# A change to a kernel

A Trainium2 kernel in raw Bass. Each change is traced through the code before it is run; then its result is given, and at the end why.

## The inputs

From the reference program:

~~~python
D_MODEL = 2048
BATCH = 1
SEQ = 256
DEPTH = 1
MEM_LEN = 256
N_BRANCH = 4
MIX_WIDTH = D_MODEL // 4
NSA_HEAD_DIM = 64
NSA_HEADS = MIX_WIDTH // NSA_HEAD_DIM
NSA_KV_GROUPS = 2
NSA_GQA = NSA_HEADS // NSA_KV_GROUPS
NSA_N_BRANCH = 3
NSA_CMP_LEN = 32
NSA_CMP_STRIDE = 16
NSA_SEL_BLOCK = 64
NSA_N_SEL = 16
NSA_WINDOW = 512
NSA_Q_BLOCK = 128
NSA_FORCE_SCORE = 1e6
HGRN_HEAD_DIM = 128
HGRN_HEADS = MIX_WIDTH // HGRN_HEAD_DIM
HGRN_CHUNK = 64
HGRN_F_MIN = 1e-6
POOL_WINDOWS = (2, 4, 8, 16)
POOL_GROUPS = 4
POOL_GROUP_DIM = MIX_WIDTH // POOL_GROUPS
SG_CHUNK = 128
SG_HEADS = 4
SG_HEAD_DIM = MIX_WIDTH // SG_HEADS
X_HEADS = 4
X_HEAD_DIM = 128
X_WIDTH = X_HEADS * X_HEAD_DIM
D_FF = 5632
CONV_WIDTH = 3
LN_EPS = 1e-5
NEG_INF = -1e30
DEEPNORM_ALPHA = (2 * DEPTH) ** 0.25
DEEPNORM_BETA = (8 * DEPTH) ** -0.25
W_IN_COLS = sum(IN_SPLITS)
N_MEM = 256
MLSTM_WIDTH = D_MODEL // 2
MLSTM_HEADS = 4
MLSTM_HEAD_DIM = MLSTM_WIDTH // MLSTM_HEADS
MLSTM_CHUNK = 64
def setup_inputs(seed=0):
    out = dict(first_inputs(seed))
    for name, value in second_inputs(seed + 1).items():
        if name != "x":
            out[name + "_2"] = value
    return out
def setup_inputs(seed=0):
    import zlib
    import numpy as np
    out = dict(_drawn_inputs(seed))
    spreads = {}
    factors = {'nsa_cmp_pos': 2.89,
     'hgrn_norm_g': 6.471,
     'pool_scale': 4.862,
     'sg_ln_g': 8.0,
     'sg_ln_b': 8.0,
     'sg_b': 5.568,
     'mem_ln_g': 8.0,
     'mem_ln_b': 7.231,
     'ffn_conv_b': 8.0,
     'conv_b_2': 8.0,
     'mh_g_2': 8.0,
     'rel_bias_2': 3.138}
    for name, (base, spread) in spreads.items():
        noise = np.random.default_rng([zlib.crc32(name.encode()), seed]).standard_normal(out[name].shape)
        drawn = base * np.exp(spread * noise) if base else spread * noise
        out[name] = jnp.asarray(drawn.astype(out[name].dtype))
    for name, factor in factors.items():
        out[name] = (out[name] * factor).astype(out[name].dtype)
    return out
~~~

## The kernel

This version passes the check below. Parts that the changes do not touch are left out, as marked.

~~~python
import itertools
from contextlib import ExitStack, contextmanager
import numpy as np
import concourse.bass as bass
from concourse import mybir
F32 = mybir.dt.float32
F32R = mybir.dt.float32r
ALU = mybir.AluOpType
ACT = mybir.ActivationFunctionType
AX = mybir.AxisListType.X
P = 128
T = 256
NT = T // P
D = 2048
DC = D // P
CB = 4
UNIT = CB * P
SLOTS = 4
NB = D // UNIT
FF = 5632
FC = FF // P
FB = FF // UNIT
# ... lines 23 to 29 left out
NCMP = 15
REL = 32
SKEW = 384
# ... lines 33 to 44 stand in the diff
          "queries", "heads"]
NARROW_AT = {name: 4 * n for n, name in enumerate(NARROW)}
GATE_UNIT = BASE["gates2"] + CB
LSTM_FILL = [(4, 3, 3, 3, 3), (4, 2, 2, 2, 2)]
F_BLOCK = [("F", s * P, P, 0, s * T) for s in range(CB)]
# ... lines 50 to 52 left out
def part_of(unit):
    if BASE["nsa_kv"] + CB <= unit < BASE["xmem"]:
# ... lines 55 to 67 left out
def shape_tables():
# ... lines 69 to 76 left out
    end = 16 * np.arange(16) + 31
# ... lines 78 to 87 left out
    mult = ((dist >= 0) & (dist <= 128)) * 1.0 + ((dist >= 0) & (dist % 4 == 0)) + ((dist >= 0) & (dist % 16 == 0))
# ... lines 89 to 97 left out
    at, n = {}, 0
    for k, v in parts.items():
        at[k] = (n, n + v.shape[1])
        n += v.shape[1]
    return at, np.concatenate(list(parts.values()), 1).astype(np.float32)
class Walk:
    def __init__(self):
        self.n, self.off = {}, {}
    def at(self, key, k=1):
        self.n[key] = self.n.get(key, 0) + k
        return self.n[key] + self.off.get(key, 0)
    def now(self, key):
        return self.n.get(key, 0) + self.off.get(key, 0)
    @contextmanager
    def loop(self, i, first, times, per):
        begin = dict(self.n)
        self.off = {k: (i - first) * v for k, v in per.items()}
        yield
        for k in set(self.n) | set(per):
            assert self.n.get(k, 0) - begin.get(k, 0) == per.get(k, 0), (k, self.n.get(k, 0) - begin.get(k, 0))
            self.n[k] = begin.get(k, 0) + per.get(k, 0) * times
        self.off = {}
# ... lines 120 to 122 left out
        self.first, self.end, self.blocks = BASE[first], BASE[end], blocks
# ... lines 124 to 130 left out
    def place(self, unit):
        n = self.complete(unit)
        return n, unit - self.first - (self.ends[n] - UNITS_OF[self.blocks[n][0]])
def narrow_blocks(tile):
    return [("N", tile[:, 0:2, :]), ("N", tile[:, 2:4, :])]
def two_blocks(nc, a, tables, out):
    tab_at, _ = shape_tables()
    ctx = ExitStack()
    with ctx:
        def place(name, at, shape, dt=F32):
            n = int(np.prod(shape[1:])) * 4
            assert at + n <= 229344, (name, at + n)
            return nc.alloc_sbuf_tensor_at(name, shape, dt, offset=at)
        def sem(name):
            return ctx.enter_context(nc.semaphore(name))
        KB = 1024
        W0 = 16512
        wraw = place("wraw", W0, [P, SLOTS, CB, UNIT])
        whi = place("whi", W0 + 32 * KB, [P, SLOTS, CB, UNIT], F32R)
        wlo = place("wlo", W0 + 64 * KB, [P, SLOTS, CB, UNIT], F32R)
        A0 = W0 + 96 * KB
        act_hl = place("act_hl", A0, [P, DC, 2, T], F32R)
        act_h, act_l = act_hl[:, :, 0, :], act_hl[:, :, 1, :]
        x_again = place("x_again", A0 + 16 * KB, [P, NB, NT, UNIT])
        X0 = A0 + 32 * KB
# ... lines 156 to 158 left out
        Y1 = X0 + 32 * KB
# ... lines 160 to 165 left out
        ident, tri, ones = (core[:, P * j:P * j + P] for j in range(3))
        prow = place("prow", Y1 + 26 * KB, [P, ROW_TILES, P])
        mem2 = place("mem2", Y1, [P, DC, T])
# ... lines 169 to 175 stand in the diff
        n_kv = place("n_kv", Y1 + 4 * KB, [P, 4, T])
        n_v = place("n_v", Y1 + 8 * KB, [P, 2, NT, P])
        n_s = place("n_s", Y1 + 10 * KB, [P, 4, T])
# ... lines 179 to 228 left out
        d_in = [[place(f"d{x}{g}", at + 4 * j * KB, [P, 4, T] if x != "v" else [P, NT, MIX]) for j, x in enumerate("qkv")]
                for g, at in ((0, X0), (1, Y1 + 16 * KB))]
        d_s = place("d_s", Y1, [P, 4, T])
        d_pt = place("d_pt", Y1 + 4 * KB, [P, NT, 4 * P])
        d_bias = [place(f"d_bias{g}", at, [P, 4, T]) for g, at in enumerate((Y1 + 8 * KB, Z0 + 12 * KB))]
        d_tab = place("d_tab", Y1 + 12 * KB, [P, 2, T])
        f_h = [place(f"f_h{j}", at, [P, CB, T], F32R) for j, at in ((0, Y1 + 12 * KB), (1, A0))]
        f_l = [place(f"f_l{j}", at, [P, CB, T], F32R) for j, at in ((0, Y1 + 24 * KB), (1, A0 + 4 * KB))]
# ... lines 237 to 242 stand in the diff
        l_tab = place("l_tab", Y1 + 18 * KB, [P, 2 * P])
        l_s = place("l_s", Y1 + 19 * KB, [P, 2, T])
# ... lines 245 to 260 left out
        ps = ctx.enter_context(nc.psum_tensor("ps", [P, 8 * 512], F32))
# ... lines 262 to 265 left out
        CROSS_TURN_AT = ((PT_, 0), (1024, 1536))
        FLIP_AT = (PT_, PO, PC)
        key_dram = nc.dram_tensor("key_dram", [P, 4 * T], F32)
# ... lines 269 to 274 stand in the diff
        first_high = sem("first_high")
        first_low = sem("first_low")
        pos_in = sem("pos_in")
        hi_done = sem("hi_done")
        lo_done = sem("lo_done")
        unit_done = sem("unit_done")
# ... lines 281 to 314 left out
        conv_done = sem("conv_done")
        silu_done = sem("silu_done")
        half_saved = sem("half_saved")
# ... lines 318 to 323 stand in the diff
        sums_read = sem("sums_read")
        tile_done = sem("tile_done")
        answer_ready = sem("answer_ready")
# ... lines 327 to 334 left out
            sizes = [8 if x in APART else 4 for x in WHOLE]
            at = WHOLE.index(name)
            return sum(sizes[:at]) + (sizes[at] if n is None else n)
# ... lines 338 to 343 stand in the diff
            return act_hl if high is act_h else alt_hl.rearrange("p two k t -> p k two t")
        def wide(ap, n):
            return ap.unsqueeze(2).to_broadcast([ap.shape[0], ap.shape[1], n])
# ... lines 347 to 357 left out
        def rows(w, r0, c0, cols=UNIT):
            return w[r0:r0 + UNIT, c0:c0 + cols].rearrange("(k p) n -> p k n", p=P)
# ... lines 360 to 374 left out
        block = ctx.enter_context(nc.Block())
        @block.sync
        def _(sp):
            w = Walk()
            def load(src, cols=UNIT, chunks=CB):
                g = w.at("unit")
                slot = (w.n["unit"] - 1) % SLOTS
                if w.n["unit"] > SLOTS:
                    sp.wait_ge(lo_done, g - SLOTS)
                sp.dma_start(wraw[:, slot, 0:chunks, 0:cols], src).then_inc(loaded[slot], 16)
            def column(mat, c0, cols=UNIT, k=D, r0=0):
                for u in range(k // UNIT):
                    load(rows(mat, r0 + u * UNIT, c0, cols), cols)
            def narrow_unit(index):
                g = w.at("unit")
                slot = (w.n["unit"] - 1) % SLOTS
                sp.wait_ge(lo_done, g - SLOTS)
                sp.dma_start(wraw[:, slot].rearrange("p k n -> p (k n)"),
                             a["narrow_units"][bass.ds(index, 1)].rearrange("one p n -> p (one n)")).then_inc(loaded[slot], 16)
# ... lines 394 to 436 left out
            def ffn(gate, gate_c, up, up_c, down):
                with sp.Fori(0, FB) as i, w.loop(i, 0, FB, {"unit": 8}):
                    for mat, c0 in ((gate, gate_c), (up, up_c)):
                        for u in range(4):
                            load(mat[u * UNIT:(u + 1) * UNIT, bass.ds(i * UNIT + c0, UNIT)]
                                 .rearrange("(k p) n -> p k n", p=P))
                with sp.Fori(0, FB) as i, w.loop(i, 0, FB, {"unit": 4}):
                    for cb in range(NB):
                        load(down[bass.ds(i * UNIT, UNIT), cb * UNIT:(cb + 1) * UNIT]
                             .rearrange("(k p) n -> p k n", p=P))
            sp.wait_ge(unit_done, BASE["merge"])
# ... lines 448 to 467 left out
            sp.wait_ge(piece_ready, pieces("mixed2"))
# ... lines 469 to 473 left out
            with sp.Fori(1, 4) as i, w.loop(i, 1, 3, {"unit": 12}):
                for name in ("xk_2", "xv_2", "xq_2"):
                    mat = a[name][0]
                    for u in range(4):
                        if name == "xv_2":
                            load(mat[u * UNIT:(u + 1) * UNIT, bass.ds(i * UNIT, UNIT)]
# ... lines 480 to 482 left out
            for units in ((0, 1, 2), (3,)):
                for cb in range(2):
                    for u in units:
# ... lines 486 to 492 stand in the diff
                    sp.wait_ge(answer_ready, NB * h + q + 1)
                    sp.dma_start(out[0, h * P:h * P + P, q * UNIT:(q + 1) * UNIT], tok[:, q, h, :]).then_inc(out_done, 16)
            sp.wait_ge(out_done, 16 * NT * NB)
        @block.scalar
        def _(act):
            w = Walk()
            def hi(n):
                for _ in range(n):
                    g = w.at("unit")
                    slot = (w.n["unit"] - 1) % SLOTS
                    act.wait_ge(loaded[slot], w.at(f"slot{slot}", 16))
                    if w.n["unit"] > SLOTS:
                        act.wait_ge(unit_done, g - SLOTS)
                    k, c = part_of(w.n["unit"] - 1)
                    act.activation(whi[:, slot, k, c], wraw[:, slot, k, c], ACT.Copy).then_inc(hi_done, 1)
            def hi_first():
                slot = w.at("unit") - 1
                for half in range(2):
                    act.wait_ge(first_half[slot][half], 16)
# ... lines 512 to 514 left out
                    x.then_inc(hi_done if half else first_high, 1)
            def hi_by_pairs(n):
                for _ in range(n):
# ... lines 518 to 521 left out
                    x.then_inc(hi_done, 1)
# ... lines 523 to 530 left out
            def save_turned(dst, src):
                act.wait_ge(turned, w.at("turned"))
                act.activation(dst, src, ACT.Copy).then_inc(turned_saved, 1)
            def gains_for(name):
                act.dma_start(gain_t[name][:, :], norm_w[name][0].partition_broadcast(P)).then_inc(gains_in, 16)
                act.dma_start(bias_t[name][:, :], norm_w[name][1].partition_broadcast(P)).then_inc(gains_in, 16)
            def high(dst, q, bank):
                act.wait_ge(flipped, w.at("flipped"))
                act.activation(dst[:, 4 * q:4 * q + 4, :], ps[:, bank:bank + 1024].rearrange("p (s t) -> p s t", s=4),
                               ACT.Copy).then_inc(high_ready, 1)
# ... lines 541 to 546 left out
            def side(q):
# ... lines 548 to 689 left out
            def ffn(ahead, following):
                per = {"unit": 8, "silu": 1, **{f"slot{s}": 32 for s in range(4)}}
                def save_half(dst, bank, done):
                    act.wait_ge(unit_done, done)
                    x = ps[:, bank:bank + 2048].rearrange("p (s two t) -> p s two t", s=CB, two=2)
                    act.activation(dst[:, :, :], x[:, :, 1, :], ACT.Copy).then_inc(half_saved, 1)
                with act.Fori(0, FB) as i, w.loop(i, 0, FB, per):
                    begun = w.now("unit") - 4
                    hi(4)
                    save_half(f_g, 0, begun + 4)
                    hi(2)
                    n = w.at("silu")
                    act.wait_ge(conv_done, n + 1)
                    act.activation(f_a[:, :, :], f_a[:, :, :], ACT.Silu).then_inc(silu_done, 1)
                    hi(2)
                    save_half(f_b, 2048, begun + 8)
                with act.Fori(0, FB - 3) as i, w.loop(i, 0, FB - 3, {"unit": 4, **{f"slot{s}": 16 for s in range(4)}}):
                    hi(4)
                act.wait_ge(hidden_ready, w.at("hidden", FB) - FB + 4)
                gains_for(following)
                if following == "x3":
                    small(b_hot[:, :], tab("hot")[0:REL, :])
                    small(b_rel[:, :], a["rel_bias_2"])
                hi(8)
                hi(ahead)
# ... lines 715 to 728 left out
            both = ps[:, 0:2048].rearrange("p (s two t) -> p s two t", s=CB, two=2)
# ... lines 730 to 768 left out
            for g in range(2):
# ... lines 770 to 774 left out
                q, k, _, o = l_in[g]
# ... lines 776 to 832 left out
                if head < 3:
                    hi(5)
            act.wait_ge(piece_ready, pieces("xb"))
# ... lines 836 to 842 stand in the diff
        @block.tensor
        def _(pe):
            w = Walk()
            def products(parts, units, hi, lo, bank, chunk=0, fresh=True, last=True, first_of=None,
                         begin=0, turning=None):
                for u in range(begin, units):
# ... lines 849 to 856 left out
                    pe.wait_ge(lo_done, n)
                    for k in range(CB):
                        begun = set()
                        for kind, c, width, h, at in parts:
# ... lines 861 to 864 left out
                            for n, (wt, op) in enumerate(((whi, hi), (whi, lo), (wlo, hi))):
                                wk = wt[:, slot, k, c:c + width]
                                if kind == "F":
                                    x = op[:, kc, :]
                                    o = ps[0:width, bank + at:bank + at + T]
                                    ins = pe.matmul(o, wk, x, start=first and n == 0, stop=stop and n == 2,
                                                    skip_group_check=True)
                                else:
                                    x = op[:, kc, h * P:h * P + P]
                                    o = ps[:, bank + at:bank + at + width]
                                    ins = pe.matmul(o, x, wk, start=first and n == 0, stop=stop and n == 2,
                                                    skip_group_check=True)
                    ins.then_inc(unit_done, 1)
            def halved_products(bank, hi, lo, first_of):
                for u in range(IN_HALVES):
# ... lines 880 to 882 left out
                    for half in range(2):
                        chunks = range(2 * half, 2 * half + 2)
                        pe.wait_ge(hi_done if half else first_high, n)
# ... lines 886 to 890 left out
                        pe.wait_ge(lo_done if half else first_low, n)
# ... lines 892 to 941 left out
            def column(parts=F_BLOCK, units=4, hi=act_h, lo=act_l, first_of=None, chunk=0, last=True, turning=None):
                b = w.at("block")
                if FIRST_GATE < b - 2 <= FIRST_GATE + 4 * NB:
                    pe.wait_ge(gate_done, b - 2 - FIRST_GATE)
                elif w.n["block"] > 2:
                    pe.wait_ge(block_saved, b - 2)
                products(parts, units, hi, lo, ((w.n["block"] - 1) % 2) * 1024, first_of=first_of, chunk=chunk,
                         last=last, turning=turning)
            def gate_columns():
# ... lines 951 to 955 left out
                for kc in range(DC):
                    for n, (wt, op) in enumerate(((whi, act_h), (whi, act_l), (wlo, act_h))):
                        ins = mm(ps[0:GATE_COLS, bank:bank + T], wt[:, slot, 0, kc * GATE_COLS:(kc + 1) * GATE_COLS],
# ... lines 959 to 977 left out
            def mm(o, left, right, start, stop):
                return pe.matmul(o, left, right, start=start, stop=stop, skip_group_check=True)
            def turn(o, src, n=P):
                k = src.shape[0]
                return pe.matmul(o, src, ident[0:k, 0:k], start=True, stop=True, is_transpose=True, skip_group_check=True)
# ... lines 983 to 1147 left out
            def last_column(name, hi, lo):
# ... lines 1149 to 1151 left out
                for u in range(3):
                    pe.wait_ge(lo_done, first + u)
                    x = tile_unit(first + u, 0, hi, lo, PC, CB * (u + 1), False, u == 2)
                x.then_inc(tile_done, 1)
                for u in range(3):
# ... lines 1157 to 1159 left out
                    tile_unit(w.at("unit"), 1, hi, lo, PC, CB * (u + 1), False, u == 2).then_inc(unit_done, 1)
# ... lines 1161 to 1164 left out
            def gate_apart(name):
                base = w.now("unit")
                both = [ps[:, s * UNIT:(s + 1) * UNIT].rearrange("p (x t) -> p x t", x=2) for s in range(CB)]
                for u in range(4):
# ... lines 1169 to 1171 left out
                    pe.wait_ge(hi_done, base + u + 1)
# ... lines 1173 to 1177 left out
                for u in range(4):
# ... lines 1179 to 1181 left out
                    pe.wait_ge(lo_done, w.at("unit"))
                    slot = (base + u) % SLOTS
                    for k in range(CB):
                        for s in range(CB):
                            mm(both[s][:, :, P:T], whi[:, slot, k, s * P:s * P + P], act_hl[:, CB * u + k, :, P:T], False, False)
# ... lines 1187 to 1192 stand in the diff
                    w.at("conv")
                    if first:
                        gate_apart(first_of)
                    else:
                        double(0, 4, act_hl)
# ... lines 1198 to 1210 stand in the diff
                        products(T_BLOCK, 1, f_h[parity], f_l[parity], cb * 1024, fresh=fresh, last=last)
                piece(True, False, 0)
                with pe.Fori(0, FB // 2 - 1) as i, w.loop(i, 0, FB // 2 - 1, {"unit": 8, "hidden": 2}):
                    piece(False, False, 1)
                    piece(False, False, 0)
                piece(False, False, 1)
                if not by_tiles:
                    piece(False, True, 0)
                    return
                pe.wait_ge(hidden_ready, w.at("hidden"))
                for h in range(NT):
                    for cb in range(NB):
                        unit = w.now("unit") - NB + cb + 1 if h else w.at("unit")
                        pe.wait_ge(lo_done, unit)
                        slot = (unit - 1) % SLOTS
                        for k in range(CB):
                            for n, (wt, op) in enumerate(((whi, f_h[0]), (whi, f_l[0]), (wlo, f_h[0]))):
                                x = mm(ps[:, cb * 1024 + h * UNIT:cb * 1024 + h * UNIT + UNIT], op[:, k, h * P:h * P + P],
                                       wt[:, slot, k, :], False, k == CB - 1 and n == 2)
                        x.then_inc(unit_done if h else tile_done, 1)
# ... lines 1231 to 1254 left out
            pe.wait_ge(lo_done, values + 4)
            tile_unit(values + 4, 0, alt_h, alt_l, PC, 3 * CB, False, True).then_inc(tile_done, 1)
            tile_unit(w.at("unit"), 1, alt_h, alt_l, PC, 3 * CB, False, True).then_inc(unit_done, 1)
# ... lines 1258 to 1271 left out
            tile_unit(w.now("unit") + 1, 0, alt_h, alt_l, bank, 0, True, True)
            pe.wait_ge(operand, after("xa1"))
            tile_unit(w.at("unit"), 1, alt_h, alt_l, bank, 0, True, True).then_inc(unit_done, 1)
# ... lines 1275 to 1288 left out
                        tile_unit(w.at("unit"), h, alt_h, alt_l, at[c], 0, True, True).then_inc(unit_done, 1)
# ... lines 1290 to 1310 left out
            for g in range(2):
                q, k, v, _ = l_in[g]
# ... lines 1313 to 1341 left out
            for g in range(2):
# ... lines 1343 to 1346 left out
                for qt in range(NT):
# ... lines 1348 to 1362 left out
                    else:
                        last = w.now("unit") + 1
# ... lines 1365 to 1377 left out
                tile_unit(w.at("unit"), 1, alt_h, alt_l, cb * 1024, 3 * CB, False, True).then_inc(unit_done, 1)
# ... lines 1379 to 1383 left out
            for head in range(4):
# ... lines 1385 to 1421 left out
                if head < 3:
                    column(T_BLOCK)
                    narrow_column(alt_h)
            column(T_BLOCK, units=3, first_of="xb", last=False)
            for cb in range(2):
                products(T_BLOCK, 4, act_h, act_l, (bank + cb * 1024) % 2048, begin=3, first_of="xb")
            column(T_BLOCK)
# ... lines 1429 to 1434 stand in the diff
            told = [0]
            def lo(n):
                for _ in range(n):
                    g = w.at("rounded")
                    slot = (w.n["rounded"] - 1) % SLOTS
                    dve.wait_ge(hi_done, g)
                    k, c = part_of(w.n["rounded"] - 1)
                    dve.tensor_tensor(wlo[:, slot, k, c], wraw[:, slot, k, c], whi[:, slot, k, c].bitcast(F32),
                                      ALU.subtract).then_inc(lo_done, 1)
            def lo_first():
                slot = w.at("rounded") - 1
                for half in range(2):
                    dve.wait_ge(hi_done if half else first_high, slot + 1)
# ... lines 1448 to 1451 left out
                    x.then_inc(lo_done if half else first_low, 1)
            def lo_by_pairs(n):
                for _ in range(n):
                    slot = w.at("rounded") - 1
                    dve.wait_ge(hi_done, slot + 1)
# ... lines 1457 to 1459 left out
                    x.then_inc(lo_done, 1)
            def lo_to(unit):
                lo(max(0, unit - w.n.get("rounded", 0)))
            def link(ins):
                ins.then_inc(dve_step, 1)
                dve.wait_ge(dve_step, w.at("step"))
            def tell(name, ins):
                told[0] += 1
                assert after(name) == told[0], name
                ins.then_inc(operand, 1)
                dve.wait_ge(operand, told[0])
            ahead = [0]
            def to_act(ins):
                ins.then_inc(shifted, 1)
# ... lines 1474 to 1478 left out
            def to_pe(ins):
                ins.then_inc(left_ready, 1)
# ... lines 1481 to 1485 left out
            def tt(dst, x, y, op):
                return dve.tensor_tensor(dst, x, y, op)
# ... lines 1488 to 1512 left out
            def two(x):
# ... lines 1514 to 1753 left out
            for l in range(8):
# ... lines 1755 to 1758 left out
                last = pv[:, :, 0, h - 1:h].to_broadcast([P, 512 // h, h])
# ... lines 1760 to 1858 left out
            def ffn(conv):
# ... lines 1860 to 1862 left out
                def whole(dst, side, bank):
                    dve.wait_ge(half_saved, w.at("half"))
                    x = ps[:, bank:bank + 2048].rearrange("p (s two t) -> p s two t", s=CB, two=2)
                    return tt(dst[:, :, :], x[:, :, 0, :], side[:, :, :], ALU.add)
                def gate_up(i, between=None):
# ... lines 1868 to 1957 left out
            both = ps[:, 0:2048].rearrange("p (s two t) -> p s two t", s=CB, two=2)
# ... lines 1959 to 2062 left out
            for g in range(2):
                q, k, _, o = l_in[g]
# ... lines 2065 to 2223 left out
            tile_low("x5", act_h, act_l, 0)
            tile_low("x5", act_h, act_l, 1)
            tile_normal("x5", 0, (3,))
            dve.wait_ge(unit_done, w.at("unit", 4))
            w.at("block")
# ... lines 2229 to 2235 stand in the diff
                    if h:
                        dve.wait_ge(unit_done, w.now("unit") - 3 + cb)
# ... lines 2238 to 2240 left out
                    link(dve.scalar_tensor_tensor(tok[:, cb, h, :], tok[:, cb, h, :], ALPHA, ps[:, o:o + UNIT], ALU.mult, ALU.add))
                    link(dve.bn_stats(bst[:, h, 6 * cb:6 * cb + 6], tok[:, cb, h, :]))
                link(dve.bn_aggr(mv[:, h, :], bst[:, h, :]))
                to_act(dve.tensor_scalar(rstd[:, h:h + 1], mv[:, h, 1:2], EPS, None, ALU.add))
                link(dve.reciprocal(rstd[:, h:h + 1], rstd[:, h:h + 1]))
                dve.wait_ge(gains_in, gains_loaded("y"))
                for q in range(NB):
                    c, t = slice(q * UNIT, (q + 1) * UNIT), tok[:, q, h, :]
                    link(dve.scalar_tensor_tensor(t, t, mv[:, h, 0:1], gain_t["y"][:, c], ALU.subtract, ALU.mult))
                    dve.scalar_tensor_tensor(t, t, rstd[:, h:h + 1], bias_t["y"][:, c], ALU.mult, ALU.add).then_inc(answer_ready, 1)
            assert w.n["unit"] == UNITS
            assert w.n["rounded"] == UNITS
def kernel(**inputs):
# ... lines 2254 to 2261 left out
    _, table = shape_tables()
# ... lines 2263 to 2288 left out
~~~

## The check

Each version is built for the chip and then run in the instruction-level simulator with its race detector on. The run must end, and the outputs must be finite and agree with the reference within bounds. A version can fail by a data race, a semaphore race, a deadlock, NaN or inf, wrong values, a read of memory that it has not written, or a refusal by the build. The simulator fills memory that was never written with NaN and refuses most reads of bytes that still belong to an earlier tile.

## Change 1, to the kernel above

~~~diff
--- before.py
+++ after.py
@@ -33,12 +33,15 @@
 STAGES = [("nsa_q", 4), ("nsa_kv", 8), ("xmem", 4), ("hgrn", 16), ("pool", 4), ("sgu", 8), ("gates", 64), ("merge", 16),
           ("mix_out", 16), ("xq", 4), ("xv", 4), ("xo", 4), ("ffn_in", 8 * FB), ("ffn_out", 4 * FB),
           ("gates2", 1), ("mlstm", 16), ("mlstm1", 16), ("dilated", 24), ("out2", 16), ("x2", 48), ("xo2", 16),
-          ("ffn2_in", 8 * FB), ("ffn2_out", 4 * FB)]
+          ("ffn2_in", 8 + 11 * (FB - 1)), ("ffn2_out", 4 * FB)]
 BASE, _n = {}, 0
 for _name, _u in STAGES:
     BASE[_name] = _n
     _n += _u
 UNITS = _n
+PARTS = ["a", "k0", "d", "b", "a", "k1", "a", "d", "k0", "a", "k1"]
+def part(i, j):
+    return BASE["ffn2_in"] + 8 + 11 * (i - 1) + j
 FIRST_GATE = 16
 IN_HALVES = 2
 NARROW = ["keys", "hgrn0", "hgrn1", "pool", "lstm0", "lstm1024", *(f"dilated{g}{c0}" for g in range(2) for c0 in (0, 1024)),
@@ -169,7 +172,7 @@
         mtok = place("mtok", X0 + 16 * KB, [P, NB, NT, UNIT])
         GAIN_AT = {"memory": (Z0, Z0 + 8 * KB), "x1": (Y1 + 12 * KB, Y1 + 20 * KB), "x2": (X0 + 4 * KB, X0 + 20 * KB),
                    "x3": (X0, X0 + 8 * KB), "x4": (Y1 + 12 * KB, Y1 + 20 * KB), "x5": (Y1 + 12 * KB, Y1 + 20 * KB),
-                   "y": (X0, X0 + 8 * KB)}
+                   "y": (X0, Y1)}
         gain_t = {k: place(f"gain_{k}", at[0], [P, D]) for k, at in GAIN_AT.items()}
         bias_t = {k: place(f"bias_{k}", at[1], [P, D]) for k, at in GAIN_AT.items()}
         n_q = place("n_q", Y1, [P, 4, T])
@@ -237,6 +240,17 @@
         f_a = place("f_a", Y1 + 16 * KB, [P, CB, T])
         f_b = place("f_b", Y1 + 20 * KB, [P, CB, T])
         f_g = place("f_g", Y1 + 24 * KB, [P, CB, T])
+        part_a = [place(f"part_a{n}", X0 + 8 * n * KB, [P, CB, UNIT]) for n in range(2)]
+        part_in_ring = {"b": 3, "k1": 0, "k0": 1, "d": 2}
+        tile_t = [place(f"tile_t{n}", X0 + (16 + 2 * n) * KB, [P, UNIT]) for n in range(4)]
+        first_t, v_t, w_t, fifth_t = tile_t
+        mix_x = place("mix_x", X0 + 24 * KB, [P, 4, CB, P])
+        h_block = place("h_block", X0 + 24 * KB, [P, CB, T])
+        mix_h = place("mix_h", Y1, [P, 4, CB, P], F32R)
+        mix_l = place("mix_l", Y1 + 8 * KB, [P, 4, CB, P], F32R)
+        gate_t = place("gate_t", Y1 + 16 * KB, [P, NT, UNIT])
+        up_t = place("up_t", Y1 + 20 * KB, [P, NT, UNIT])
+        h_stage = [place(f"h_stage{n}", X0 + (8 + 4 * n) * KB, [P, CB, T]) for n in range(2)]
         l_in = [[place(f"l{x}{g}", at + 4 * j * KB, [P, 4, T] if x in "qk" else [P, NT, MIX]) for j, x in enumerate("qkvo")]
                 for g, at in ((0, X0), (1, Z0))]
         l_norm = place("l_norm", Y1 + 16 * KB, [P, MIX])
@@ -269,6 +283,7 @@
         memory_dram = nc.dram_tensor("memory_dram", [P, 2, DC, T], F32)
         gate_dram = nc.dram_tensor("gate_dram", [4, NB, P, 4 * T], F32)
         kept_dram = nc.dram_tensor("kept_dram", [P, NB, NT, UNIT], F32)
+        hidden_dram = nc.dram_tensor("hidden_dram", [FB, P, CB, T], F32)
         bias_dram = nc.dram_tensor("bias_dram", [8, P, SKEW], F32)
         loaded = [sem(f"loaded{j}") for j in range(SLOTS)]
         first_half = [[sem(f"first_half{u}{h}") for h in range(2)] for u in range(IN_HALVES)]
@@ -318,6 +333,25 @@
         silu_used = sem("silu_used")
         gate_used = sem("gate_used")
         hidden_ready = sem("hidden_ready")
+        part_in = {name: sem(f"part_in_{name}") for name in ("a0", "a1", "d", "b", "k0", "k1")}
+        first_sum_in = sem("first_sum_in")
+        second_sum_in = sem("second_sum_in")
+        third_sum_made = sem("third_sum_made")
+        fourth_sum_made = sem("fourth_sum_made")
+        mixes_made = sem("mixes_made")
+        mixes_high = sem("mixes_high")
+        mixes_ready = sem("mixes_ready")
+        first_copied = sem("first_copied")
+        fifth_copied = sem("fifth_copied")
+        gates_read = sem("gates_read")
+        gates_mapped = sem("gates_mapped")
+        ups_read = sem("ups_read")
+        tokens_hidden = sem("tokens_hidden")
+        hidden_turned = sem("hidden_turned")
+        turned_copied = sem("turned_copied")
+        block0_hidden = sem("block0_hidden")
+        hidden_out = sem("hidden_out")
+        stage_in = [sem(f"stage_in{n}") for n in range(2)]
         bias_made = sem("bias_made")
         bias_saved = sem("bias_saved")
         bias_out = sem("bias_out")
@@ -338,6 +372,14 @@
         def col(name, c=0, n=1):
             t, r = ROW_AT[name]
             return pcol[:, t, r + c:r + c + n]
+        def part_name(i, j):
+            name = PARTS[j - 1]
+            return f"a{i % 2}" if name == "a" else name
+        def part_raw(i, j):
+            name = PARTS[j - 1]
+            return part_a[i % 2][:, :, :] if name == "a" else wraw[:, part_in_ring[name]]
+        def flat(x):
+            return x.rearrange("p (k t) -> p k t", k=CB)
         def narrow(ap):
             return ap.rearrange("p k (h n) -> p (k h) n", h=2)
         def both_halves(high):
@@ -486,7 +528,40 @@
                         load(rows(a["xo_2"][0], u * UNIT, cb * UNIT))
             column(a["xo_2"][0], 2 * UNIT)
             column(a["xo_2"][0], 3 * UNIT)
-            ffn(a["w1_2"][0], 0, a["w3_2"][0], 0, a["w2_2"][0])
+            gate, up, down = a["w1_2"][0], a["w3_2"][0], a["w2_2"][0]
+            column(gate, 0)
+            column(up, 0)
+            def load_part(i, j, mat, u):
+                sp.dma_start(part_raw(i, j), rows(mat, u * UNIT, i * UNIT)).then_inc(part_in[part_name(i, j)], 16)
+            for i in range(1, FB):
+                ring = BASE["ffn2_in"]
+                sp.wait_ge(lo_done, part(i - 2, 10) if i > 2 else ring)
+                load_part(i, 1, gate, 0)
+                sp.wait_ge(lo_done, part(i - 1, 9) if i > 1 else ring + 5)
+                load_part(i, 2, gate, 2)
+                sp.wait_ge(lo_done, part(i - 1, 8) if i > 1 else ring + 6)
+                load_part(i, 3, up, 1)
+                if i > 1:
+                    sp.wait_ge(fourth_sum_made, i - 1)
+                else:
+                    sp.wait_ge(lo_done, ring + 7)
+                load_part(i, 4, gate, 1)
+                sp.wait_ge(lo_done, part(i - 1, 11) if i > 1 else ring + 8)
+                load_part(i, 6, up, 2)
+                sp.wait_ge(lo_done, part(i, 2))
+                load_part(i, 9, gate, 3)
+                sp.wait_ge(lo_done, part(i, 6))
+                load_part(i, 11, up, 3)
+            w.at("unit", 11 * (FB - 1))
+            for cb in range(NB):
+                if cb == 0:
+                    sp.wait_ge(fourth_sum_made, FB - 1)
+                else:
+                    sp.wait_ge(lo_done, part(FB - 1, (0, 11, 9, 8)[cb]))
+                load(rows(down, 0, cb * UNIT))
+            with sp.Fori(1, FB) as i, w.loop(i, 1, FB - 1, {"unit": 4}):
+                for cb in range(NB):
+                    load(down[bass.ds(i * UNIT, UNIT), cb * UNIT:(cb + 1) * UNIT].rearrange("(k p) n -> p k n", p=P))
             assert w.n["unit"] == UNITS
             for h in range(NT):
                 for q in range(NB):
@@ -836,7 +911,87 @@
             gains_for("x5")
             hi(11)
             norm_apart(act_h)
-            ffn(0, "y")
+            def hi_part(i, j):
+                g = w.at("unit")
+                assert g == part(i, j)
+                if PARTS[j - 1] == "a" and j > 1:
+                    if j == 5:
+                        act.wait_ge(first_sum_in, 16 * i)
+                    elif j == 7:
+                        act.wait_ge(third_sum_made, i)
+                    else:
+                        act.wait_ge(fourth_sum_made, i)
+                elif j == 8:
+                    act.wait_ge(second_sum_in, 16 * i)
+                else:
+                    act.wait_ge(part_in[part_name(i, j)], w.at(f"part {part_name(i, j)}", 16))
+                act.wait_ge(unit_done, g - SLOTS)
+                act.activation(whi[:, (g - 1) % SLOTS], part_raw(i, j), ACT.Copy).then_inc(hi_done, 1)
+            def send_hidden(n):
+                act.dma_start(hidden_dram.ap()[n], h_block[:, :, :]).then_inc(hidden_out, 16)
+            def copy_turned(n, banks):
+                act.wait_ge(hidden_turned, n)
+                act.wait_ge(hidden_out, 16 * n)
+                for half, bank in enumerate(banks):
+                    act.activation(h_block[:, 2 * half:2 * half + 2, :], ps[:, bank * UNIT:(bank + 1) * UNIT]
+                                   .rearrange("p (s t) -> p s t", s=2), ACT.Copy).then_inc(turned_copied, 1)
+                act.wait_ge(turned_copied, 2 * n)
+                send_hidden(n)
+            def load_stage(n):
+                act.wait_ge(hidden_out, 16 * (n + 1))
+                act.dma_start(h_stage[n % 2][:, :, :], hidden_dram.ap()[n]).then_inc(stage_in[n % 2], 16)
+            def save_half(dst, bank, done):
+                act.wait_ge(unit_done, done)
+                x = ps[:, bank:bank + 2048].rearrange("p (s two t) -> p s two t", s=CB, two=2)
+                act.activation(dst[:, :, :], x[:, :, 1, :], ACT.Copy).then_inc(half_saved, 1)
+            ring = BASE["ffn2_in"]
+            assert w.now("unit") == ring + 4
+            hi(4)
+            save_half(f_g, 0, ring + 4)
+            act.wait_ge(mixes_made, 1)
+            act.activation(mix_h[:, :, :, :], mix_x[:, :, :, :], ACT.Copy).then_inc(mixes_high, 1)
+            hi_part(1, 1)
+            hi_part(1, 2)
+            n = w.at("silu", FB + 1)
+            act.wait_ge(conv_done, n + 1)
+            act.activation(f_a[:, :, :], f_a[:, :, :], ACT.Silu).then_inc(silu_done, 1)
+            hi_part(1, 3)
+            hi_part(1, 4)
+            save_half(f_b, 2048, ring + 8)
+            for i in range(1, FB):
+                hi_part(i, 5)
+                if i == 1:
+                    act.wait_ge(block0_hidden, 1)
+                    send_hidden(0)
+                if i == FB - 1:
+                    act.wait_ge(lo_done, part(i - 1, 10))
+                    load_stage(0)
+                    load_stage(1)
+                act.activation(first_t[:, :], ps[:, 0:UNIT], ACT.Copy).then_inc(first_copied, 1)
+                hi_part(i, 6)
+                hi_part(i, 7)
+                hi_part(i, 8)
+                if i > 1:
+                    copy_turned(i - 1, (2, 4))
+                hi_part(i, 9)
+                act.activation(fifth_t[:, :], ps[:, 5 * UNIT:6 * UNIT], ACT.Copy).then_inc(fifth_copied, 1)
+                hi_part(i, 10)
+                hi_part(i, 11)
+                for n in range(4):
+                    hi_part(i + 1, n + 1) if i < FB - 1 else hi(1)
+                    if 1 <= n <= 2:
+                        act.wait_ge(gates_read, 2 * i - 2 + n)
+                        act.activation(gate_t[:, n - 1, :], gate_t[:, n - 1, :], ACT.Silu).then_inc(gates_mapped, 1)
+            for n in range(2, FB):
+                act.wait_ge(hidden_ready, FB + n - 1)
+                load_stage(n)
+                hi(2)
+                if n == 2:
+                    copy_turned(FB - 1, (6, 7))
+                hi(2)
+                if n == 4:
+                    gains_for("y")
+            hi(4)
             for h in range(NT):
                 mapping((rstd[:, h:h + 1], rstd[:, h:h + 1], ACT.Sqrt))
             assert w.n["unit"] == UNITS
@@ -1187,6 +1342,58 @@
                             x = mm(both[s][:, 0, :], wlo[:, slot, k, s * P:s * P + P], act_hl[:, CB * u + k, 0, :], False,
                                    u + k == 2 * CB - 2)
                     x.then_inc(unit_done, 1)
+            def tokens_of(t, c):
+                return act_h[:, c:c + CB, t * P:t * P + P], act_l[:, c:c + CB, t * P:t * P + P]
+            def mixed_tokens(n):
+                return mix_h[:, n], mix_l[:, n]
+            def part_products(x, banks, begin, end):
+                n = w.at("unit")
+                pe.wait_ge(lo_done, n)
+                slot = (n - 1) % SLOTS
+                for k in range(CB):
+                    for (h, l), bank in zip(x, banks):
+                        for j, (wt, op) in enumerate(((whi, h), (whi, l), (wlo, h))):
+                            ins = mm(ps[:, bank * UNIT:(bank + 1) * UNIT], op[:, k, :], wt[:, slot, k, :],
+                                     bank in begin and k + j == 0, bank in end and k == CB - 1 and j == 2)
+                ins.then_inc(unit_done, 1)
+            def turn_hidden(n, banks):
+                pe.wait_ge(tokens_hidden, n)
+                for c in range(CB):
+                    for h in range(NT):
+                        at = banks[c // 2] * UNIT + (c % 2) * T + h * P
+                        x = turn(ps[:, at:at + P], up_t[:, h, c * P:c * P + P])
+                x.then_inc(hidden_turned, 1)
+            def seven_products(i):
+                both = lambda c: (tokens_of(0, c), tokens_of(1, c))
+                assert w.now("unit") == part(i, 0)
+                if i > 1:
+                    pe.wait_ge(first_copied, i - 1)
+                else:
+                    pe.wait_ge(conv_done, w.now("conv") + 1)
+                part_products([tokens_of(0, 0)], (0,), (0,), (0,))
+                if i > 1:
+                    pe.wait_ge(gates_read, 2 * (i - 1))
+                else:
+                    pe.wait_ge(silu_used, w.at("used"))
+                part_products(both(2 * CB), (1, 6), (1, 6), ())
+                if i > 1:
+                    pe.wait_ge(ups_read, 2 * (i - 1))
+                else:
+                    pe.wait_ge(mixes_ready, 1)
+                part_products([mixed_tokens(3)], (3,), (3,), ())
+                part_products([tokens_of(0, CB)], (1,), (), ())
+                if i > 1:
+                    turn_hidden(i - 1, (2, 4))
+                    pe.wait_ge(fifth_copied, i - 1)
+                part_products([mixed_tokens(2)], (5,), (5,), (5,))
+                part_products(both(2 * CB), (3, 7), (7,), ())
+                if i > 1:
+                    pe.wait_ge(turned_copied, 2 * (i - 1))
+                part_products([mixed_tokens(1)], (2,), (2,), (2,))
+                part_products([mixed_tokens(0)], (4,), (4,), (4,))
+                part_products(both(3 * CB), (1, 6), (), (1,))
+                part_products([tokens_of(1, CB)], (6,), (), (6,))
+                part_products(both(3 * CB), (3, 7), (), (3, 7))
             def ffn(first_of, by_tiles=False):
                 def gate_up(first=False):
                     pe.wait_ge(conv_done, w.now("conv") + 1)
@@ -1198,13 +1405,28 @@
                     pe.wait_ge(silu_used, w.at("used"))
                     double(2048, 4, act_hl)
                 gate_up(True)
-                per = {"unit": 8, "conv": 1, "used": 1}
-                with pe.Fori(1, FB) as i, w.loop(i, 1, FB - 1, per):
-                    gate_up()
+                if by_tiles:
+                    for i in range(1, FB):
+                        seven_products(i)
+                else:
+                    per = {"unit": 8, "conv": 1, "used": 1}
+                    with pe.Fori(1, FB) as i, w.loop(i, 1, FB - 1, per):
+                        gate_up()
                 def piece(fresh, last, parity):
                     pe.wait_ge(hidden_ready, w.at("hidden"))
                     for cb in range(NB):
-                        if fresh and cb == 0:
+                        if fresh and by_tiles:
+                            if cb == 0:
+                                pe.wait_ge(first_copied, FB - 1)
+                                pe.wait_ge(gates_read, 2 * (FB - 1))
+                            elif cb == 1:
+                                pe.wait_ge(ups_read, 2 * (FB - 1))
+                            elif cb == 2:
+                                turn_hidden(FB - 1, (6, 7))
+                                pe.wait_ge(fifth_copied, FB - 1)
+                            else:
+                                pe.wait_ge(turned_copied, 2 * (FB - 1))
+                        elif fresh and cb == 0:
                             pe.wait_ge(conv_done, w.now("conv") + 1)
                         elif fresh and cb == 2:
                             pe.wait_ge(silu_used, w.at("used"))
@@ -1429,6 +1651,14 @@
             last_column("x5", act_h, act_l)
             ffn("x5", by_tiles=True)
             assert w.n["unit"] == UNITS
+        @block.gpsimd
+        def _(pool):
+            for i in range(1, FB):
+                second = rows(a["w3_2"][0], 0, i * UNIT)
+                pool.wait_ge(lo_done, part(i, 1))
+                pool.dma_start(part_a[i % 2][:, :, :], second, accum_op=ALU.add).then_inc(first_sum_in, 16)
+                pool.wait_ge(third_sum_made, i)
+                pool.dma_start(part_raw(i, 8), second, accum_op=ALU.add).then_inc(second_sum_in, 16)
         @block.vector
         def _(dve):
             w = Walk()
@@ -2229,7 +2459,106 @@
             kept(tile_sum(3, 1, PC))
             tile_statistics(3, 1)
             second_tile("x5", 422)
-            ffn(False)
+            def lo_part(i, j):
+                g = w.at("rounded")
+                assert g == part(i, j)
+                slot = (g - 1) % SLOTS
+                dve.wait_ge(hi_done, g)
+                dve.tensor_tensor(wlo[:, slot], part_raw(i, j), whi[:, slot].bitcast(F32), ALU.subtract).then_inc(lo_done, 1)
+            def mixes():
+                x = {}
+                for (t, c), dst in zip(((0, 0), (0, CB), (1, 0), (1, CB)), tile_t):
+                    h, l = act_h[:, c:c + CB, t * P:t * P + P], act_l[:, c:c + CB, t * P:t * P + P]
+                    x[t, c] = flat(dst[:, :])
+                    link(tt(x[t, c], h.bitcast(F32), l.bitcast(F32), ALU.add))
+                link(tt(mix_x[:, 0], x[1, 0], x[0, 0], ALU.subtract))
+                link(tt(mix_x[:, 1], x[1, CB], mix_x[:, 0], ALU.subtract))
+                link(tt(mix_x[:, 2], x[1, 0], x[1, CB], ALU.subtract))
+                tt(mix_x[:, 3], x[0, CB], mix_x[:, 1], ALU.subtract).then_inc(mixes_made, 1)
+                dve.wait_ge(mixes_high, 1)
+                tt(mix_l[:, :, :, :], mix_x[:, :, :, :], mix_h[:, :, :, :].bitcast(F32), ALU.subtract).then_inc(mixes_ready, 1)
+                dve.wait_ge(mixes_ready, 1)
+            def whole(dst, side, bank):
+                dve.wait_ge(half_saved, w.at("half"))
+                x = ps[:, bank:bank + 2048].rearrange("p (s two t) -> p s two t", s=CB, two=2)
+                return tt(dst[:, :, :], x[:, :, 0, :], side[:, :, :], ALU.add)
+            def bank_of(n):
+                return ps[:, n * UNIT:(n + 1) * UNIT]
+            def split_piece(n):
+                p = n % 2
+                dve.wait_ge(stage_in[p], 16 * (n // 2 + 1))
+                link(dve.tensor_copy(f_h[p][:, :, :], h_stage[p][:, :, :]))
+                tt(f_l[p][:, :, :], h_stage[p][:, :, :], f_h[p][:, :, :].bitcast(F32), ALU.subtract).then_inc(hidden_ready, 1)
+                dve.wait_ge(hidden_ready, w.at("hidden"))
+            ring = BASE["ffn2_in"]
+            assert w.n["rounded"] == ring + 4
+            dve.sem_inc(silu_used, 1)
+            w.at("used")
+            lo(3)
+            mixes()
+            dve.wait_ge(unit_done, ring + 4)
+            whole(f_a, f_g, 0).then_inc(conv_done, 1)
+            dve.wait_ge(conv_done, w.at("conv"))
+            lo(1)
+            for j in (1, 2, 3):
+                lo_part(1, j)
+            dve.wait_ge(unit_done, ring + 8)
+            link(whole(f_b, f_b, 2048))
+            dve.wait_ge(silu_done, w.at("silu"))
+            tt(h_block[:, :, :], f_a[:, :, :], f_b[:, :, :], ALU.mult).then_inc(silu_used, 1)
+            dve.wait_ge(silu_used, w.at("used"))
+            dve.sem_inc(block0_hidden, 1)
+            lo_part(1, 4)
+            for i in range(1, FB):
+                a_raw, last = part_a[i % 2][:, :, :], i == FB - 1
+                def next_low(j):
+                    lo(1) if last else lo_part(i + 1, j)
+                lo_part(i, 5)
+                dve.wait_ge(lo_done, part(i, 5))
+                tt(a_raw, a_raw, part_raw(i, 3), ALU.add).then_inc(third_sum_made, 1)
+                lo_part(i, 6)
+                lo_part(i, 7)
+                dve.wait_ge(lo_done, part(i, 7))
+                tt(a_raw, a_raw, part_raw(i, 4), ALU.add).then_inc(fourth_sum_made, 1)
+                lo_part(i, 8)
+                lo_part(i, 9)
+                lo_part(i, 10)
+                dve.wait_ge(first_copied, i)
+                dve.wait_ge(unit_done, part(i, 7))
+                link(tt(v_t[:, :], bank_of(2), first_t[:, :], ALU.subtract))
+                lo_part(i, 11)
+                dve.wait_ge(unit_done, part(i, 8))
+                link(tt(w_t[:, :], bank_of(4), v_t[:, :], ALU.add))
+                dve.wait_ge(fifth_copied, i)
+                link(tt(v_t[:, :], v_t[:, :], fifth_t[:, :], ALU.add))
+                if last:
+                    split_piece(0)
+                    split_piece(1)
+                next_low(1)
+                dve.wait_ge(unit_done, part(i, 9))
+                tt(gate_t[:, 0, :], bank_of(1), first_t[:, :], ALU.add).then_inc(gates_read, 1)
+                next_low(2)
+                dve.wait_ge(unit_done, part(i, 10))
+                tt(gate_t[:, 1, :], bank_of(6), w_t[:, :], ALU.subtract).then_inc(gates_read, 1)
+                dve.wait_ge(gates_read, 2 * i)
+                link(tt(w_t[:, :], w_t[:, :], fifth_t[:, :], ALU.add))
+                next_low(3)
+                if i > 1:
+                    dve.wait_ge(hidden_turned, i - 1)
+                dve.wait_ge(unit_done, part(i, 11))
+                tt(up_t[:, 0, :], bank_of(3), v_t[:, :], ALU.add).then_inc(ups_read, 1)
+                tt(up_t[:, 1, :], bank_of(7), w_t[:, :], ALU.add).then_inc(ups_read, 1)
+                dve.wait_ge(ups_read, 2 * i)
+                dve.wait_ge(gates_mapped, 2 * i)
+                tt(up_t[:, :, :], up_t[:, :, :], gate_t[:, :, :], ALU.mult).then_inc(tokens_hidden, 1)
+                dve.wait_ge(tokens_hidden, i)
+                next_low(4)
+            for n in range(2, FB):
+                lo(4)
+                dve.wait_ge(unit_done, BASE["ffn2_out"] + 4 * (n - 1))
+                split_piece(n)
+            lo(4)
+            w.at("unit", UNITS - w.now("unit"))
             ahead[0] = 0
             for h in range(NT):
                 for cb in range(NB):
~~~

### Trace

1. The hunks in order.
   - `STAGES`: "ffn2_in" becomes 8 + 11·10 = 118 units. `PARTS` and `part(i, j)` are added.
   - `GAIN_AT["y"]`: the bias moves from X0+8K to Y1.
   - New SBUF names over X0 and Y1: `part_a`, `tile_t`, `mix_x`, `h_block`, `mix_h`, `mix_l`, `gate_t`, `up_t`, `h_stage`.
   - New DRAM `hidden_dram`, about twenty new semaphores, and three helpers.
   - SP: part loads into `part_a` and wraw slots, then the down matrix.
   - ACT: `ffn(0, "y")` is replaced by inline code.
   - PE: `seven_products`, banks 0 to 7, and new waits in `piece`.
   - Pool: accumulating DMAs into `part_a` and the `d` slot.
   - DVE: `ffn(False)` is replaced by inline code.

2. Do the seven products give gate and up? Let A11, A12, A21, A22 be token tile by chunk group, and B11, B21, B12, B22 be gate 0, gate 1, up 0, up 1.
   - `mix_x` holds m0 = A21−A11, m1 = A22−m0, m2 = A21−A22, m3 = A12−m1.
   - Raw parts are B11, B11+B12 (part 5), S = B11+B12+B22 (part 7), S+B21 (part 10), and B22+B12 (part 8).
   - Gate for tile 0 is bank 1 + first = A12·B21 + A11·B11.
   - Gate for tile 1 is A22(S+B21) − m0(B22+B12) − m1·S + A11·B11. This reduces to A21·B11 + A22·B21.
   - Up for tile 0 is m3·B22 + m1·S − A11·B11 + m2(B11+B12) = A11·B12 + A12·B22.
   - Up for tile 1 reduces to A21·B12 + A22·B22.
   
   Chunks 8 to 15 enter by `both(2 * CB)` and `both(3 * CB)`. The algebra holds.

3. Ring slots. The stages before "ffn2_in" sum to 421, so `ring` = 421. Unit ring+5 = 426 uses slot 425 % 4 = 1, which is `k0`. Units 427, 428 and 429 use slots 2, 3 and 0, which are `d`, `b` and `k1`. The i = 1 waits on ring+5, ring+6, ring+7 and ring+8 therefore name the right readers. For i = 2, `k0` waits on part(1, 9), `d` on part(1, 8), `b` on `fourth_sum_made` 1 and `k1` on part(1, 11); each is that slot's last reader. For i = 10 the pattern is the same.

4. Accumulating DMAs. They are issued from Pool, and the Trainium skill's DMA page ties accumulate to SWDGE on GpSimd. Could the first sum land while `part_a` is still being rounded? `pool.wait_ge(lo_done, part(i, 1))` closes this, since `lo` follows `hi` of the same part. The second sum into `d` waits on `third_sum_made`, after which DVE has read `d`. Part 8 then waits on `second_sum_in`. Closed.

5. Overlaps inside X0 and Y1. `h_block` lies over `mix_x`, and its first write follows `mixes_high` and `mixes_ready` on DVE. `h_stage` (X0+8K to X0+16K) lies over `part_a1`, last used by i = 9. ACT waits on `lo_done` part(9, 10) before `load_stage`, so that overlap is ordered. Whether earlier owners of X0 are finished at `lo_done` 421 depends on left-out lines.

6. `hidden_out` counts. `copy_turned(n)` waits for 16·n before rewriting `h_block`, so one send is in flight at a time. `load_stage(10)` needs 176, reached after `copy_turned(10, ...)` at n = 2. No trouble there.

7. Counters for block 0, shared by ACT, PE and DVE. ACT's first-FFN path is the printed `ffn`, still defined. It carries a `following == "x3"` branch, so it serves the earlier FFN; the call is in a left-out line. Its loop has `"silu": 1` over FB = 11 trips, and `Walk.loop` leaves n["silu"] = begin + 11. Inside, trip t waits with `n = w.at("silu")` and `act.wait_ge(conv_done, n + 1)`, giving 2 to 12. PE agrees: it waits for 1 to 11 in `gate_up`, then `now + 1` = 12 in the first `piece`. So `conv_done` stands at 12 when the first FFN ends.

8. Second FFN on the other engines. PE's `gate_up(True)` waits for 11+1 = 12, already true. `seven_products(1)` then waits on `w.now("conv") + 1` = 13. DVE does one `whole(f_a, f_g, 0).then_inc(conv_done, 1)` in the new code, which brings the semaphore to 13. DVE later waits on `silu_done` at `w.at("silu")` = 12. All of this fits one new increment.

9. Second FFN on ACT. The line is `n = w.at("silu", FB + 1)`. `at` adds k to the running count: 11 + 12 = 23. The next line, `act.wait_ge(conv_done, n + 1)`, asks for 24. Would the count be 0 beforehand, giving 12 and a wait for 13? That would need an ACT first FFN that never advanced "silu". Yet the printed loop advances it by 11, and the removed second call relied on the carry: from 0 it would have waited on 2, already passed, and applied Silu to an unready `f_a`. So the count is 11 and the wait is for 24.

10. Can `conv_done` reach 24? The new DVE block has no other increment of it. Even the old second FFN, with eleven increments from 12, ended at 23. ACT halts after `hi_part(1, 2)`. It never issues Silu, so `silu_done` stays at 11. DVE completes `lo_part(1, 2)`, then needs `hi_done` for part (1, 3), which ACT never gives. PE runs out of `lo_done`, and SP waits too. Every engine stands still.

11. Weighing. The product algebra, slot reuse and sums agree. The possible hazard in X0 rests on unseen lines. The ACT wait for 24 against 13 is met on every schedule, in block 0, before most of the new machinery runs. The forecast is a hang at `act.wait_ge(conv_done, n + 1)`.

Verdict before the run: it deadlocks (chance of passing: 9 in 100).

### Result

The version deadlocked.

~~~text
DeadlockException: Deadlock detected!
simulate(): machine quiescent with 7 timeline(s) still parked — deadlock:
  The program has branches, so an instruction said to be still to come may never run.
  Core 0: ACT is stuck at I-2795 (Activation, kernel.py:957): conv_done (Sem161) is 13 and must be >= 24. Everything found on this core that adds to it has run; DVE I-20113 (TensorTensor, kernel.py:1717) is the last in program order.
  Core 0: PE is stuck at I-14715 (EventSemaphore, just before kernel.py:1134): silu_used (Sem164) is 13 and must be >= 14. DVE I-20128 (TensorTensor, kernel.py:1717) would add 1, but comes 4 instructions after I-20122, where DVE is stuck.
  Core 0: SP is stuck at I-1030 (DMACopy, kernel.py:535): lo_done (Sem112) is 431 and must be >= 435. DVE I-20122 (TensorTensor, kernel.py:2467) would add 1, but DVE is stuck at it; 151 more instructions would add to it.
  Core 0: PL is stuck at I-17298 (DMACopy, kernel.py:1661): third_sum_made (Sem175) is 0 and must be >= 1. DVE I-20136 (TensorTensor, kernel.py:1717) would add 1, but comes 8 instructions after I-20122, where DVE is stuck; 9 more instructions would add to it.
  Core 0: DVE is stuck at I-20122 (TensorTensor, kernel.py:2467): hi_done (Sem111) is 431 and must be >= 432. ACT I-2798 (Activation, kernel.py:929) would add 1, but comes 2 instructions after I-2795, where ACT is stuck; 151 more instructions would add to it.
~~~

## Trying a fix

Step 9 found this fault: ACT's stop at `conv_done` 13 against 24 is its `w.at("silu", FB + 1)`, 11 + 12 + 1. A repair must advance "silu" once, matching DVE's single increment and single Silu; adding increments would falsify the count.

~~~diff
--- before.py
+++ after.py
@@ -953,5 +953,5 @@
             hi_part(1, 1)
             hi_part(1, 2)
-            n = w.at("silu", FB + 1)
+            n = w.at("silu")
             act.wait_ge(conv_done, n + 1)
             act.activation(f_a[:, :, :], f_a[:, :, :], ACT.Silu).then_inc(silu_done, 1)
~~~

With "silu" going from 11 to 12, ACT waits for `conv_done` 13, the value DVE reaches, and its Silu brings `silu_done` to 12. DVE then raises `silu_used` to PE's 14, and the parts can proceed. Slots, banks and the `hidden_out` counts agree when recounted. The risk left is a race, or a loss of accuracy in the sums, in blocks 1 to 10, which the halted run never reached. Chance of passing: 80 in 100.

The patched version passed the check.

The run confirms that a single advance of "silu" cures the deadlock, and that the parts and sums of blocks 1 to 10 pass; the patched version was not run on a chip. It gives up no part of the change. Three texts of the try need correcting. "Must advance" is too strict: no later line of ACT reads "silu", so a plain wait for 13 in that place would do as well. "Single Silu" holds for `f_a` alone: ACT also maps `gate_t` twenty times. "Never reached" is false for block 1: the halted run rounded its parts 1 and 2.

## Why change 1 failed

A wait must not exceed the increments that can run before it; the rule comes from the code. Before the change the second call of `ffn` kept it: each trip advanced "silu" by one, and PE's printed waits ask for one increment of `conv_done` for each trip; DVE's own lines for it are left out.

A chip would hang too: no other printed line raises `conv_done` there, and the Trainium skill's page on hangs lists unsatisfiable semaphore waits as a cause (not run).

The trace in hindsight. The forecast was right. Step 9 decided it, with steps 8 and 10, by which `conv_done` stops at 13.

Step 10 is false in "PE runs out of `lo_done`": PE is parked on `silu_used`, which is 13 and must be at least 14, in `seven_products(1)`, at `pe.wait_ge(silu_used, w.at("used"))`. Step 1 undercounts in "about twenty new semaphores": the diff makes 25, six of them in `part_in` and two in `stage_in`.

Step 5 left the earlier owners of X0 to left-out lines, and step 7 inferred the first FFN's call, which stands in one. The reported 24 settles the count of 11, and the patched version answers step 5's doubt for the simulator only.

To carry over. When code that uses a semaphore carried over from an earlier stage is rewritten, add each counter's carried value to the new argument. Compare the resulting wait with the value that the semaphore already has plus the increments that can still run before the wait.
